# A change to a kernel

A Trainium2 kernel in raw Bass. Each change is traced through the code before it is run; then its result is given, and at the end why.

## The inputs

From the reference program:

~~~python
D_MODEL = 1024
BATCH = 1
SEQ = 512
DEPTH = 1
N_META = 16
HEAD_DIM = 64
SB_HEADS = D_MODEL // (2 * HEAD_DIM)
RW_HEADS = D_MODEL // (2 * HEAD_DIM)
SB_WIDTH = SB_HEADS * HEAD_DIM
RW_WIDTH = RW_HEADS * HEAD_DIM
DECAY_LORA = 64
AAA_LORA = 64
GATE_LORA = 128
RW_SHIFT_WIDTH = 3 * RW_WIDTH + DECAY_LORA + AAA_LORA + GATE_LORA
P_IN = 3 * SB_WIDTH + RW_SHIFT_WIDTH + 2 * D_MODEL
D_FF = -(-8 * D_MODEL // (3 * 256)) * 256
Q_BLOCK = 128
RMS_EPS = 1e-6
GN_EPS = 64e-5
kernel_name = 'hybrid_stickbreak_rwkv7_block'
_drawn_inputs = setup_inputs
def setup_inputs(seed: int = 0) -> dict:
    key = jax.random.key(seed)
    ks = jax.random.split(key, 26)
    nrm = lambda k, shape, s: jax.random.normal(k, shape, jnp.float32) * s
    L = DEPTH
    return {
        'x': nrm(ks[0], (BATCH, SEQ, D_MODEL), 1.0),
        'meta_tokens': nrm(ks[1], (N_META, D_MODEL), 1.0),
        'norm_mix_pre': 1.0 + nrm(ks[2], (L, D_MODEL), 0.05),
        'norm_mix_post': 1.0 + nrm(ks[3], (L, D_MODEL), 0.05),
        'w_in': nrm(ks[4], (L, D_MODEL, P_IN), D_MODEL ** -0.5),
        'rw_shift_mu': jax.random.uniform(ks[5], (L, RW_SHIFT_WIDTH), jnp.float32),
        'rw_decay_up': nrm(ks[6], (L, DECAY_LORA, RW_WIDTH), 0.5 * DECAY_LORA ** -0.5),
        'rw_decay_base': jax.random.uniform(ks[7], (L, RW_WIDTH), jnp.float32, -6.0, -1.0),
        'rw_aaa_up': nrm(ks[8], (L, AAA_LORA, RW_WIDTH), AAA_LORA ** -0.5),
        'rw_aaa_base': nrm(ks[9], (L, RW_WIDTH), 0.1),
        'rw_gate_up': nrm(ks[10], (L, GATE_LORA, RW_WIDTH), GATE_LORA ** -0.5),
        'rw_k_k': 0.85 + nrm(ks[11], (L, RW_WIDTH), 0.1),
        'rw_k_a': 1.0 + nrm(ks[12], (L, RW_WIDTH), 0.1),
        'rw_r_k': nrm(ks[13], (L, RW_HEADS, HEAD_DIM), 0.1),
        'rw_ln_gain': 1.0 + nrm(ks[14], (L, RW_WIDTH), 0.05),
        'rw_ln_bias': nrm(ks[15], (L, RW_WIDTH), 0.02),
        'w_branch_sb': nrm(ks[16], (L, SB_WIDTH, D_MODEL), SB_WIDTH ** -0.5),
        'w_branch_rw': nrm(ks[17], (L, RW_WIDTH, D_MODEL), RW_WIDTH ** -0.5),
        'w_out': nrm(ks[18], (L, D_MODEL, D_MODEL), D_MODEL ** -0.5),
        'norm_ffn_pre': 1.0 + nrm(ks[19], (L, D_MODEL), 0.05),
        'norm_ffn_post': 1.0 + nrm(ks[20], (L, D_MODEL), 0.05),
        'w_ffn_gate': nrm(ks[21], (L, D_MODEL, D_FF), D_MODEL ** -0.5),
        'w_ffn_up': nrm(ks[22], (L, D_MODEL, D_FF), D_MODEL ** -0.5),
        'w_ffn_down': nrm(ks[23], (L, D_FF, D_MODEL), D_FF ** -0.5),
    }
def setup_inputs(seed=0):
    import zlib
    import numpy as np
    out = dict(_drawn_inputs(seed))
    spreads = {}
    factors = {'rw_decay_up': 5.002, 'rw_aaa_base': 2.815, 'rw_ln_bias': 5.548}
    for name, (base, spread) in spreads.items():
        noise = np.random.default_rng([zlib.crc32(name.encode()), seed]).standard_normal(out[name].shape)
        drawn = base * np.exp(spread * noise) if base else spread * noise
        out[name] = __import__('jax').numpy.asarray(drawn.astype(out[name].dtype))
    for name, factor in factors.items():
        out[name] = (out[name] * factor).astype(out[name].dtype)
    return out
~~~

## The kernel

This version passes the check below. Parts that the changes do not touch are left out, as marked.

~~~python
from contextlib import ExitStack
import concourse.bass as bass
from concourse import mybir
F32 = mybir.dt.float32
F32R = mybir.dt.float32r
U8 = mybir.dt.uint8
ALU = mybir.AluOpType
ACT = mybir.ActivationFunctionType
P = 128
D = 1024
SEQ = 512
META = 16
T = META + SEQ
HALF = T // 2
KT = D // P
HD = 64
PAIRS = 4
C = 64
PAD = C - META
NC_ = 1 + SEQ // C
TP = NC_ * C
LEVELS = 6
DFF = 2816
FT = DFF // P
QB = SEQ // P
RMS_EPS = 1e-6
GN_EPS = 64e-5
DEC = 0.6065306597126334
BIG_Z = 40.0
N_ZERO = 9
HIDDEN = -1e30
SQ, SK, SV, RR, RK, RV, XWA, XG, GSB, GRW = 0, 4, 8, 12, 16, 20, 24, 25, 26, 34
V_MU, V_DB, V_AB, V_KK, V_KA, V_RK, V_LG, V_LB = 0, 14, 18, 22, 26, 30, 34, 38
NVEC = 42
K_ID, K_TRI, K_CTRI, K_BLK, K_BDS, K_LE, K_RST = 0, 128, 256, 384, 512, 640, 704
NK = K_RST + T
NB = LEVELS * P
RAW = 4
SPL = 2
BLOCKS = (4, 0, 1, 2, 3)
ORDER = [("xwa", XWA, 0), ("xg", XG, 0)]
# ... lines 42 to 44 left out
N_IN = len(ORDER)
AHEAD = 3
MERGE = []
for _j in range(KT + AHEAD):
    if _j >= AHEAD:
        MERGE += [("branch", _j - AHEAD)]
    if _j < KT:
        MERGE += [("gate_sb", _j), ("gate_rw", _j)]
U_MIX = N_IN
U_OUT = U_MIX + 3 * KT
U_FFN = U_OUT + KT
U_DOWN = U_FFN + 2 * FT
N_UNITS = U_DOWN + FT
N_FFN_LOOP = 2 * FT // RAW
assert U_FFN % SPL == 0 and 2 * FT % RAW == 0 and RAW % SPL == 0
PREP_PE = ["decay", "aaa", "norm"]
PREP_ACT = ["sig", "ksq", "aaa", "inc", "inv", "exc", "rnorm"]
PREP_DVE = ["csum", "max", "recip", "kkn", "a", "bneg", "b", "k_a", "kmod", "rk"]
PREP_POOL = ["csum_x", "kk", "chunk", "r", "k"]
INV_ITEMS = {"B": ([], [], [], ["b0", "b1"]),
# ... lines 65 to 68 left out
SEQ_ITEMS = {"K": ([], [], [], ["k0", "k1", "a0", "a1", "kh", "bh"]),
# ... lines 70 to 74 left out
ATT_ITEMS = {**{f"Q{_j}": ([f"Q{_j}"], [f"z{_j}"], [], [f"m{_j}"] if _j < 4 else []) for _j in range(5)},
# ... lines 76 to 82 left out
ITEMS = {"inv": INV_ITEMS, "seq": SEQ_ITEMS, "att": ATT_ITEMS}
POST_PE = ["mean0", "mean1", "var0", "var1", "gate0", "gate1"]
POST_ACT = ["sq0", "sq1", "sqrt0", "sqrt1", "hi0", "hi1"]
POST_DVE = ["centre0", "centre1", "var0", "recip0", "var1", "recip1"] + \
           ["norm0", "gain0", "norm1", "gain1", "out0", "out1"]
POST_POOL = ["bonus0", "bonus1", "lo0", "lo1"]
# ... lines 89 to 91 left out
TAIL_FFN = ["silu", "act", "hi", "lo"]
TAIL_2 = [f"{s}{b}" for b in range(QB) for s in ("ms", "rec")] + \
         [f"{s}{b}" for b in range(QB) for s in ("z", "res")]
FFN_AT = len(TAIL_1)
LAST_AT = FFN_AT + FT * len(TAIL_FFN)
def after(steps, n, step):
    return n * len(steps) + steps.index(step) + 1
def mixing_order():
# ... lines 100 to 112 left out
    rounds = half * (NC_ - 1) + len(inverse) + 2
    order = [("inv", 0, "B")]
    taken = 0
    for r in range(rounds):
# ... lines 117 to 123 left out
        lots = [[("inv", c, inverse[r - half * c]) for c in range(e, NC_, 2) if 0 <= r - half * c < len(inverse)]
                for e in range(2)] + [seq]
        for i, lot in enumerate(lots):
            order += lot
            upto = (3 * r + i + 1) * len(att) // (3 * rounds)
            order += att[taken:upto]
            taken = upto
    return order
MIXING = mixing_order()
MIX_PE, MIX_ACT, MIX_DVE, MIX_POOL = (
    [(kind, n, step) for kind, n, item in MIXING for step in ITEMS[kind][item][e]] for e in range(4))
def upto(steps, kind, n, step):
    return steps.index((kind, n, step)) + 1
def build(nc, x, meta, w_in, w_sb, w_rw, w_out, w_g, w_u, w_d, decay_up, aaa_up, gate_up,
          vecs, g_mix_pre, g_mix_post, g_ffn_pre, g_ffn_post, kf, kb, out):
    with ExitStack() as ctx:
        def sem(name):
            return ctx.enter_context(nc.semaphore(name))
# ... lines 142 to 144 left out
        def sb(name, shape, dt=F32):
            size = 1
            for n in shape[1:]:
                size *= n
            size *= 1 if dt == U8 else 4
            t = nc.alloc_sbuf_tensor_at(name, shape, dt, offset=cursor[0])
            cursor[0] += (size + 31) // 32 * 32
            assert cursor[0] <= end, (name, cursor[0], end)
            return t
        raw_at = cursor[0]
        raw = [sb(f"w_raw{i}", [P, 1024]) for i in range(RAW)]
        w_hi, w_lo, split_at = [], [], []
        for i in range(SPL):
            split_at.append(cursor[0])
            w_hi.append(sb(f"w_hi{i}", [P, 1024], F32R))
            w_lo.append(sb(f"w_lo{i}", [P, 1024], F32R))
        consts = sb("consts", [P, NK])
        bytes_ = sb("byte_masks", [P, NB], U8)
# ... lines 163 to 171 left out
        reset = consts[:, K_RST:K_RST + T]
        h_hi = sb("h_hi", [P, KT, T], F32R)
        h_lo = sb("h_lo", [P, KT, T], F32R)
        ffn_at = cursor[0]
        qT = sb("qT", [P, PAIRS, SEQ])
# ... lines 177 to 218 left out
        def bd(name):
            return sb(name, [P, PAIRS, P])
        def st(name):
            return sb(name, [P, PAIRS, C])
# ... lines 223 to 230 left out
        NS = 1280 + SEQ
# ... lines 232 to 242 left out
        cursor[0] = mix_at
        mg_hi = sb("merged_hi", [P, KT, SEQ], F32R)
        mg_lo = sb("merged_lo", [P, KT, SEQ], F32R)
        sig_t = [sb(f"sig_t{i}", [P, SEQ]) for i in range(2 * AHEAD)]
        mrg_t = [sb(f"merge_t{i}", [P, SEQ]) for i in range(2)]
# ... lines 248 to 264 left out
        act_at = cursor[0]
        act_hi = sb("act_hi", [P, FT, SEQ], F32R)
        act_lo = sb("act_lo", [P, FT, SEQ], F32R)
        ffn_t = [sb(f"ffn_t{i}", [P, SEQ]) for i in range(2)]
        ffn_u = [sb(f"ffn_u{i}", [P, SEQ]) for i in range(2)]
        cursor[0] = act_at
        ztok = [sb(f"z_tok{b}", [P, D]) for b in range(QB)]
        psum = ctx.enter_context(nc.psum_tensor("psum", [P, 8, 512], F32))
        def bank(b, n=512):
            return psum[:, b, 0:n]
        def both(b):
            return psum[:, b:b + 2, 0:HALF]
        def halves(ap):
            return ap.rearrange("p (a b) -> p a b", a=2)
        def quads(b, n):
            return psum[:, b, 0:PAIRS * n].rearrange("p (q n) -> p q n", q=PAIRS)
# ... lines 281 to 288 left out
        w_hi_done = sem("w_hi_done")
        w_split = sem("w_split")
        w_used = sem("w_used")
        n_sq = sem("norm_sq")
        n_dve = sem("norm_dve")
# ... lines 294 to 316 left out
        gate_out = sem("gate_out")
        mrg_dve = sem("merge_dve")
        mrg_hi = sem("merge_hi")
        tail_sq = sem("tail_sq")
        tail_rs = sem("tail_rs")
        tail_dve = sem("tail_dve")
        f_sig = sem("ffn_sig")
        n_rows = sem("norm_rows_free")
        stored = sem("stored")
        block = ctx.enter_context(nc.Block())
        def tile_of(w, f):
            return w[:, f * P:(f + 1) * P].rearrange("(k p) n -> p k n", p=P)
        def raw3(u, k=KT):
            return raw[u % RAW][:, 0:k * P].rearrange("p (k n) -> p k n", k=k)
        def load_unit(sp, u):
            if u >= RAW:
                sp.wait_ge(w_split, u - RAW + 1)
            if u < U_MIX:
                sp.dma_start(raw3(u), tile_of(w_in, ORDER[u][1])).then_inc(w_in_raw[u % RAW], 16)
            elif u < U_OUT:
                kind, j = MERGE[u - U_MIX]
                if kind == "branch":
                    half = KT // 2
                    sp.dma_start(raw3(u)[:, 0:half], tile_of(w_sb, j)).then_inc(w_in_raw[u % RAW], 16)
                    sp.dma_start(raw3(u)[:, half:KT], tile_of(w_rw, j)).then_inc(w_in_raw[u % RAW], 16)
                else:
                    f = (GSB if kind == "gate_sb" else GRW) + j
                    sp.dma_start(raw3(u), tile_of(w_in, f)).then_inc(w_in_raw[u % RAW], 16)
            elif u < U_FFN:
                k = u - U_OUT
                sp.dma_start(raw[u % RAW][:], w_out[k * P:(k + 1) * P, :]).then_inc(w_in_raw[u % RAW], 16)
            else:
                k = u - U_DOWN
                sp.dma_start(raw[u % RAW][:], w_d[k * P:(k + 1) * P, :]).then_inc(w_in_raw[u % RAW], 16)
        def landed(u):
            n = sum(1 + (U_MIX <= v < U_OUT and MERGE[v - U_MIX][0] == "branch")
                    for v in range(u % RAW, u + 1, RAW))
            return 16 * n
        def hi_unit(act, u):
            act.wait_ge(w_in_raw[u % RAW], landed(u))
            if u >= SPL:
                act.wait_ge(w_used, u - SPL + 1)
            nc.scalar.activation(w_hi[u % SPL][:], raw[u % RAW][:], ACT.Copy).then_inc(w_hi_done, 1)
        def lo_unit(dve, u):
            dve.wait_ge(w_hi_done, u + 1)
            nc.vector.tensor_sub(w_lo[u % SPL][:], raw[u % RAW][:],
                                 w_hi[u % SPL][:].bitcast(F32)).then_inc(w_split, 1)
        def products(u, w0, outs, xh, xl, kts, last=False):
            hi, lo = w_hi[u % SPL], w_lo[u % SPL]
            n = 0
            total = 3 * len(kts)
            for i, k in enumerate(kts):
                for w, xs in ((hi, xh), (hi, xl), (lo, xh)):
                    for o, (c0, c1) in outs:
                        mm = nc.tensor.matmul(o, w[:, (w0 + i) * P:(w0 + i + 1) * P], xs[:, k, c0:c1],
                                              start=(n == 0), stop=(n == total - 1))
                    n += 1
            return mm
        WIDTH = [SEQ - P * j for j in range(QB)] + [SEQ]
        OFF = [sum(WIDTH[:j]) for j in range(QB + 1)]
        KEYS = [(META + P * j, P) for j in range(QB)] + [(0, META)]
        PART = (slice(0, NS // 2), slice(NS // 2, NS))
        I0, I1 = (0, 2), (1, 3)
        S0, S1 = 4, 5
        CBANK, QBANK = 6, 7
        def cols(c):
            return slice(c * C, (c + 1) * C)
        def top(ap, h):
            return ap[h * C:(h + 1) * C, :, h * C:(h + 1) * C]
        def y_of(p):
            return ar[:, 0, p, C:TP]
        @block.sync
        def _(sp):
# ... lines 390 to 401 left out
            for u in range(2, U_FFN):
                if u == U_OUT + RAW:
                    sp.wait_ge(w_used, U_OUT)
                    for i, g in enumerate((g_mix_post, g_ffn_pre, g_ffn_post)):
                        sp.dma_start(grows[:, i, :], g.to_broadcast([P, D])).then_inc(rows_in, 16)
                    sp.dma_start(resid[:], x.rearrange("(b p) d -> p b d", p=P)).then_inc(resid_in, 16)
# ... lines 408 to 410 left out
            with sp.Fori(0, N_FFN_LOOP) as i:
                for s in range(RAW):
                    sp.wait_ge(w_split, i * RAW + (U_FFN + s - RAW + 1))
                    f = i * (RAW // 2) + s // 2
                    w = (w_g, w_u)[s % 2]
                    sl = (U_FFN + s) % RAW
                    sp.dma_start(raw[sl][:, :].rearrange("p (k n) -> p k n", k=KT),
                                 w.rearrange("(k p) n -> p k n", p=P)[:, :, bass.ds(f * P, P)]
                                 ).then_inc(w_in_raw[sl], 16)
            for u in range(U_DOWN, N_UNITS):
                load_unit(sp, u)
            for b in range(QB):
                sp.wait_ge(tail_dve, LAST_AT + TAIL_2.index(f"res{b}") + 1)
                sp.dma_start(out[b * P:(b + 1) * P, :], resid[:, b, :]).then_inc(stored, 16)
            sp.wait_ge(stored, 16 * QB)
        @block.gpsimd
        def _(pool):
# ... lines 428 to 435 left out
            for p in range(PAIRS):
# ... lines 437 to 441 left out
                pool.wait_ge(shifted, 2 + 3 * p + 2)
                g.tensor_scalar(kkn[:], kp[p % 2][:], vcol[:, V_KK + p:V_KK + p + 1], None,
                                ALU.mult).then_inc(prep_pool, 1)
                pool.wait_ge(prep_act, after(PREP_ACT, p, "inc"))
# ... lines 446 to 456 left out
            g.memset(zs[0][:, OFF[4]:NS], 0.0).then_inc(mix_zero, 1)
            pool.wait_ge(w_used, N_IN)
            g.memset(zs[1][:, OFF[4]:NS], 0.0).then_inc(mix_zero, 1)
            pool.wait_ge(mix_zero, N_ZERO)
# ... lines 461 to 494 left out
            for r in range(PAIRS // 2):
# ... lines 496 to 499 left out
                for q in range(2):
                    pool.wait_ge(post_act, after(POST_ACT, r, f"hi{q}"))
                    p = 2 * r + q
                    g.tensor_sub(orw_lo[:, p, :], yo[q][:], orw_hi[:, p, :].bitcast(F32)).then_inc(post_pool, 1)
        def late_items():
            gates = [m for m in MERGE if m[0] != "branch"][:2 * AHEAD]
            it = iter(range(2 * AHEAD))
            items = [("osb", 0)]
            for r in range(2):
                items += [("mean", r), ("unit", next(it)), ("var", r), ("unit", next(it)), ("gate", r),
                          ("unit", next(it))]
            return items + [("unit", i) for i in range(2 * AHEAD, len(MERGE))]
        LATE = late_items()
        def gate_no(i):
            kind, j = MERGE[i]
            return 2 * j + (kind == "gate_rw")
        def norm_cols(b):
            return (0, META) if b == 4 else (META + P * b, P)
        @block.scalar
        def _(act):
            s_ = nc.scalar
            def norm_hi(n, width, c0):
                for h in range(2):
                    act.wait_ge(n_tp, n + h + 1)
                    s_.activation(h_hi[:, 4 * h:4 * h + 4, c0:c0 + width], quads((n + h) % 4, width),
                                  ACT.Copy).then_inc(n_hi, 1)
            def square(i):
                b = BLOCKS[i]
                n = META if b == 4 else P
                act.wait_ge(x_in[b], 16)
                s_.activation(xn[b][0:n, :], xb[b][0:n, :], ACT.Square,
                              accum_out=small[0:n, b:b + 1]).then_inc(n_sq, 1)
            def root(i):
                b = BLOCKS[i]
                act.wait_ge(n_dve, 2 * i + 3)
                s_.activation(small[:, 24 + b:25 + b], small[:, 16 + b:17 + b], ACT.Sqrt).then_inc(n_rs, 1)
# ... lines 536 to 549 left out
            n_shift = 0
            for u, (kind, f, p) in enumerate(ORDER):
                act.wait_ge(w_used, u + 1)
                if u == 0:
                    act.wait_ge(edge, 9)
# ... lines 555 to 566 left out
                else:
                    s_.activation(qT[:, p, :], bank(2 * (u % 2)), ACT.Copy, scale=HD ** -0.5).then_inc(in_out, 1)
                if u + 2 != U_MIX + 1:
                    hi_unit(act, u + 2)
# ... lines 571 to 660 left out
            for kind, i in LATE:
# ... lines 662 to 678 left out
                if kind == "unit":
                    u = U_MIX + i
                    what, j = MERGE[i]
                    act.wait_ge(w_used, u + 1)
                    if what == "branch":
                        hi_unit(act, u + 2)
                        act.wait_ge(mrg_dve, 4 * j + 3)
                        s_.activation(mg_hi[:, j, :], mrg_t[0][:], ACT.Copy).then_inc(mrg_hi, 1)
                    else:
                        n = gate_no(i)
                        if j >= AHEAD:
                            act.wait_ge(mrg_dve, 4 * (j - AHEAD) + 2)
                        s_.activation(sig_t[n % (2 * AHEAD)][:], bank(n % 2), ACT.Sigmoid).then_inc(gate_out, 1)
                        hi_unit(act, u + 2)
            for k in range(KT):
                hi_unit(act, U_OUT + k + 2)
            def tail_squares(n):
                for b in range(QB):
                    s_.activation(ztok[b][:], psum[:, 2 * b:2 * b + 2, :], ACT.Square,
                                  accum_out=small[:, b:b + 1]).then_inc(tail_sq, 1)
            act.wait_ge(w_used, U_FFN)
            tail_squares(0)
            for b in range(QB):
                act.wait_ge(tail_dve, TAIL_1.index(f"rec{b}") + 1)
                s_.activation(small[:, 24 + b:25 + b], small[:, 16 + b:17 + b], ACT.Sqrt).then_inc(tail_rs, 1)
            for b in range(QB):
                act.wait_ge(tail_dve, TAIL_1.index(f"res{b}") + 1)
                s_.activation(ztok[b][:], resid[:, b, :], ACT.Square,
                              accum_out=small[:, b:b + 1]).then_inc(tail_sq, 1)
            for b in range(QB):
                act.wait_ge(tail_dve, TAIL_1.index(f"rec_f{b}") + 1)
                s_.activation(small[:, 24 + b:25 + b], small[:, 16 + b:17 + b], ACT.Sqrt).then_inc(tail_rs, 1)
            for b in range(QB):
                norm_hi(10 + 2 * b, P, P * b)
            with act.Fori(0, N_FFN_LOOP) as i:
                for s in range(RAW):
                    u0 = U_FFN + s
                    act.wait_ge(w_used, i * RAW + (u0 + 1))
                    if s % 2 == 0:
                        t = s // 2
                        act.wait_ge(tail_dve, i * (2 * len(TAIL_FFN)) + (FFN_AT + (t - 2) * len(TAIL_FFN) + 1))
                        s_.activation(ffn_t[t][:], bank(2 * t), ACT.Sigmoid).then_inc(f_sig, 1)
                    v = u0 + 2
                    act.wait_ge(w_in_raw[v % RAW], i * 16 + landed(v))
                    s_.activation(w_hi[v % SPL][:], raw[v % RAW][:], ACT.Copy).then_inc(w_hi_done, 1)
            for k in range(2, FT):
                hi_unit(act, U_DOWN + k)
            act.wait_ge(w_used, N_UNITS)
            tail_squares(1)
            for b in range(QB):
                act.wait_ge(tail_dve, LAST_AT + TAIL_2.index(f"rec{b}") + 1)
                s_.activation(small[:, 24 + b:25 + b], small[:, 16 + b:17 + b], ACT.Sqrt).then_inc(tail_rs, 1)
        @block.vector
        def _(dve):
            v_ = nc.vector
            def norm_lo(n, width, c0):
                for h in range(2):
                    dve.wait_ge(n_hi, n + h + 1)
                    v_.tensor_sub(h_lo[:, 4 * h:4 * h + 4, c0:c0 + width], quads((n + h) % 4, width),
                                  h_hi[:, 4 * h:4 * h + 4, c0:c0 + width].bitcast(F32)).then_inc(n_lo, 1)
            def mean(i):
                b = BLOCKS[i]
                dve.wait_ge(n_sq, i + 1)
                v_.tensor_scalar(small[:, 8 + b:9 + b], small[:, b:b + 1], 1.0 / D, RMS_EPS,
                                 ALU.mult, ALU.add).then_inc(n_dve, 1)
                dve.wait_ge(n_dve, 2 * i + 2)
                v_.reciprocal(small[:, 16 + b:17 + b], small[:, 8 + b:9 + b]).then_inc(n_dve, 1)
            v_.memset(small[:, 0:6], 1.0).then_inc(n_dve, 1)
            mean(0)
            for i, b in enumerate(BLOCKS):
                n = META if b == 4 else P
                if i + 1 < len(BLOCKS):
# ... lines 751 to 766 left out
            n_shift = 0
            for u, (kind, f, p) in enumerate(ORDER):
                if kind in ("xwa", "xg", "r", "k", "v"):
                    st = stage[n_shift % 3]
# ... lines 771 to 796 left out
                if q in range(PAIRS) and step == 1:
                    dve.wait_ge(prep_pe, after(PREP_PE, q, "norm"))
                    v_.tensor_scalar(halves(ksq[:]), both(4), 1e-24, None, ALU.max).then_inc(prep_dve, 1)
                    dve.wait_ge(prep_dve, after(PREP_DVE, q, "max"))
                    v_.reciprocal(rnorm[:], ksq[:]).then_inc(prep_dve, 1)
# ... lines 802 to 820 left out
            dve.wait_ge(mix_zero, N_ZERO)
            dve.wait_ge(w_split, U_MIX + 1)
            v_.tensor_copy(tri_r[:], consts[:, K_TRI:K_TRI + 2 * P]).then_inc(tri_ok, 1)
            def pairs_of(ap):
                return ap.unsqueeze(1).to_broadcast([P, PAIRS, ap.shape[1]])
            def twice(ap):
                return ap.unsqueeze(2).to_broadcast([P, PAIRS, 2, C])
            def bd4(ap):
                return ap.rearrange("p q (h n) -> p q h n", h=2)
            def mask4(ap):
                return ap.rearrange("p (h n) -> p h n", h=2).unsqueeze(1).to_broadcast([P, PAIRS, 2, C])
            for kind, n, s in MIXING:
# ... lines 833 to 862 left out
                if kind == "att" and s == "M":
# ... lines 864 to 867 left out
                    for i in (1, 0):
                        v_.tensor_scalar(sp_[:, PART[i]], zs[h % 2][:, PART[i]], BIG_Z, None,
                                         ALU.min).then_inc(mix_dve, 1)
                if kind == "att" and s[0] == "L":
# ... lines 872 to 874 left out
                if kind == "att" and s[0] == "H":
                    part = PART[int(s[1])]
                    dve.wait_ge(mix_dve, upto(MIX_DVE, "att", h, f"max{s[1]}"))
                    v_.tensor_copy(sp_hi[:, part], sp_[:, part]).then_inc(mix_dve, 1)
                    dve.wait_ge(mix_dve, upto(MIX_DVE, "att", h, f"hi{s[1]}"))
                    v_.tensor_sub(sp_lo[:, part], sp_[:, part], sp_hi[:, part].bitcast(F32)).then_inc(mix_dve, 1)
                if kind == "att" and s[0] == "C":
# ... lines 882 to 887 left out
            for kind, i in LATE:
                if kind == "osb":
                    lo_unit(dve, U_MIX + 1)
                if kind == "mean":
                    for q in range(2):
                        dve.wait_ge(post_pe, after(POST_PE, i, f"mean{q}"))
                        y = y_of(2 * i + q)
                        v_.scalar_tensor_tensor(y, bank(4 + q), -1.0 / HD, y, ALU.mult, ALU.add).then_inc(post_dve, 1)
                if kind == "var":
                    for q in range(2):
                        dve.wait_ge(post_pe, after(POST_PE, i, f"var{q}"))
                        if i:
                            dve.wait_ge(post_act, after(POST_ACT, i - 1, f"sqrt{q}"))
                        v_.tensor_scalar(yvar[q][:], bank(6 + q), 1.0 / HD, GN_EPS, ALU.mult, ALU.add).then_inc(post_dve, 1)
                        dve.wait_ge(post_dve, after(POST_DVE, i, f"var{q}"))
                        v_.reciprocal(yrec[q][:], yvar[q][:]).then_inc(post_dve, 1)
                if kind == "gate":
# ... lines 905 to 912 left out
                    for q in range(2):
                        p = 2 * i + q
                        dve.wait_ge(post_pool, after(POST_POOL, i, f"bonus{q}"))
                        dve.wait_ge(post_pe, after(POST_PE, i, f"gate{q}"))
                        v_.tensor_mul(yo[q][:], bank(4 + q), y_of(p)).then_inc(post_dve, 1)
                if kind == "unit":
                    u = U_MIX + i
                    what, j = MERGE[i]
                    lo_unit(dve, u + 2)
                    if what == "branch":
                        n = 2 * j
                        dve.wait_ge(w_used, u + 1)
                        dve.wait_ge(gate_out, n + 2)
                        if j:
                            dve.wait_ge(mrg_dve, 4 * j)
                        b = 2 + 2 * (j % 2)
                        v_.tensor_mul(mrg_t[0][:], bank(b), sig_t[n % (2 * AHEAD)][:]).then_inc(mrg_dve, 1)
                        v_.tensor_mul(mrg_t[1][:], bank(b + 1), sig_t[(n + 1) % (2 * AHEAD)][:]).then_inc(mrg_dve, 1)
                        dve.wait_ge(mrg_dve, 4 * j + 2)
                        v_.tensor_add(mrg_t[0][:], mrg_t[0][:], mrg_t[1][:]).then_inc(mrg_dve, 1)
                        dve.wait_ge(mrg_hi, j + 1)
                        v_.tensor_sub(mg_lo[:, j, :], mrg_t[0][:], mg_hi[:, j, :].bitcast(F32)).then_inc(mrg_dve, 1)
            for k in range(KT):
                lo_unit(dve, U_OUT + k + 2)
            def mean_square(at, steps, b, name, squares):
                dve.wait_ge(tail_sq, squares)
                v_.tensor_scalar(small[:, 8 + b:9 + b], small[:, b:b + 1], 1.0 / D, RMS_EPS,
                                 ALU.mult, ALU.add).then_inc(tail_dve, 1)
                dve.wait_ge(tail_dve, at + steps.index(f"ms{name}{b}") + 1)
                v_.reciprocal(small[:, 16 + b:17 + b], small[:, 8 + b:9 + b]).then_inc(tail_dve, 1)
            def add_normed(at, steps, b, row, roots):
                dve.wait_ge(tail_rs, roots)
                v_.scalar_tensor_tensor(ztok[b][:].rearrange("p (a n) -> p a n", a=2), psum[:, 2 * b:2 * b + 2, :],
                                        small[:, 24 + b:25 + b], grows[:, row, :].rearrange("p (a n) -> p a n", a=2),
                                        ALU.mult, ALU.mult).then_inc(tail_dve, 1)
                dve.wait_ge(tail_dve, at + steps.index(f"z{b}") + 1)
                v_.tensor_add(resid[:, b, :], resid[:, b, :], ztok[b][:]).then_inc(tail_dve, 1)
            for b in range(QB):
                mean_square(0, TAIL_1, b, "", b + 1)
# ... lines 952 to 957 left out
            for b in range(QB):
                dve.wait_ge(tail_rs, QB + b + 1)
                v_.scalar_tensor_tensor(ztok[b][:], resid[:, b, :], small[:, 24 + b:25 + b],
                                        grows[:, 1, :], ALU.mult, ALU.mult).then_inc(tail_dve, 1)
            for b in range(QB):
                norm_lo(10 + 2 * b, P, P * b)
            with dve.Fori(0, N_FFN_LOOP) as i:
                per = 2 * len(TAIL_FFN)
                for s in range(RAW):
                    u0 = U_FFN + s
                    v = u0 + 2
                    dve.wait_ge(w_hi_done, i * RAW + (v + 1))
                    v_.tensor_sub(w_lo[v % SPL][:], raw[v % RAW][:], w_hi[v % SPL][:].bitcast(F32)).then_inc(w_split, 1)
                    if s % 2 == 1:
                        t = s // 2
                        at = FFN_AT + t * len(TAIL_FFN)
                        dve.wait_ge(f_sig, i * 2 + (t + 1))
                        v_.tensor_mul(ffn_t[t][:], bank(2 * t), ffn_t[t][:]).then_inc(tail_dve, 1)
                        dve.wait_ge(tail_dve, i * per + (at + 1))
                        v_.tensor_mul(ffn_u[t][:], bank(2 * t + 1), ffn_t[t][:]).then_inc(tail_dve, 1)
                        dve.wait_ge(tail_dve, i * per + (at + 2))
                        tile = i * 2 + t
                        v_.tensor_scalar(act_hi[:, bass.ds(tile, 1), :], ffn_u[t][:].unsqueeze(1), 1.0, None,
                                         ALU.mult).then_inc(tail_dve, 1)
                        dve.wait_ge(tail_dve, i * per + (at + 3))
                        v_.tensor_tensor(act_lo[:, bass.ds(tile, 1), :], ffn_u[t][:].unsqueeze(1),
                                         act_hi[:, bass.ds(tile, 1), :].bitcast(F32),
                                         ALU.subtract).then_inc(tail_dve, 1)
            for k in range(2, FT):
                lo_unit(dve, U_DOWN + k)
            for b in range(QB):
                mean_square(LAST_AT, TAIL_2, b, "", 2 * QB + b + 1)
            for b in range(QB):
                add_normed(LAST_AT, TAIL_2, b, 2, 2 * QB + b + 1)
        @block.tensor
        def _(pe):
            t_ = nc.tensor
            def norm_transpose(n, src, width):
                for h in range(2):
                    if n + h >= 4:
                        pe.wait_ge(n_lo, n + h - 3)
                    for k in range(4):
                        f = (4 * h + k) * P
                        mm = t_.transpose(quads((n + h) % 4, width)[:, k, :], src[0:width, f:f + P],
                                          ident[0:width, 0:width])
                    mm.then_inc(n_tp, 1)
            pe.wait_ge(ident_in, 16)
            for i, b in enumerate(BLOCKS):
                pe.wait_ge(n_x, i + 1)
                norm_transpose(2 * i, xn[b][:, :], META if b == 4 else P)
            pe.wait_ge(vec_in, 16)
            t_.transpose(psum[:, 7, 0:NVEC], vrow[:], ident[0:NVEC, 0:NVEC]).then_inc(vec_tp, 1)
            pe.wait_ge(n_lo, 10)
            pe.wait_ge(vec_ok, 2)
            for u, (kind, f, p) in enumerate(ORDER):
                pe.wait_ge(w_split, u + 1)
                if u >= 2:
                    pe.wait_ge(in_out, u - 1)
                b = 2 * (u % 2)
                if kind == "sq":
                    outs = [(bank(b), (META, T))]
                else:
                    outs = [(bank(b, HALF), (0, HALF)), (bank(b + 1, HALF), (HALF, T))]
                products(u, 0, outs, h_hi, h_lo, range(KT)).then_inc(w_used, 1)
                q, step = divmod(u - 5, 4)
                hv = ((0, HALF), (HALF, T))
                if u == 2:
                    pe.wait_ge(const_in, 16 * 5)
                if q in range(PAIRS) and step == 0:
                    pe.wait_ge(lora_act, 1)
                    if q:
                        pe.wait_ge(prep_dve, after(PREP_DVE, q - 1, "max"))
                    for i, (c0, c1) in enumerate(hv):
                        mm = t_.matmul(bank(4 + i, HALF), lora[0:64, q * P:q * P + P], twx[0:64, c0:c1], start=True, stop=True)
                    mm.then_inc(prep_pe, 1)
                if q - 1 in range(PAIRS) and step == 0:
                    pe.wait_ge(prep_dve, after(PREP_DVE, q - 1, "rk"))
                    for i, (c0, c1) in enumerate(hv):
                        mm = t_.matmul(bank(6 + i, HALF), blk, rkp[:, c0:c1], start=True, stop=True)
                    mm.then_inc(bonus_pe, 1)
                if q in range(PAIRS) and step == 1:
                    if q:
                        pe.wait_ge(bonus_dve, q)
                    pe.wait_ge(shifted, 1)
                    for i, (c0, c1) in enumerate(hv):
                        mm = t_.matmul(bank(6 + i, HALF), lora[64:P, q * P:q * P + P], twx[64:P, c0:c1], start=True, stop=True)
                    mm.then_inc(prep_pe, 1)
                    pe.wait_ge(prep_act, after(PREP_ACT, q, "ksq"))
                    for i, (c0, c1) in enumerate(hv):
                        mm = t_.matmul(bank(4 + i, HALF), blk, ksq[:, c0:c1], start=True, stop=True)
                    mm.then_inc(prep_pe, 1)
                if 19 <= u < 23:
                    o = u - 19
# ... lines 1051 to 1055 left out
                    for b4 in range(QB):
                        t_.transpose(quads(4, P)[:, b4, :], vst[o % 2][:, META + P * b4:META + P * b4 + P], ident)
                    t_.transpose(psum[0:META, 5, 0:P], vst[o % 2][:, 0:META], ident).then_inc(v_tp, 1)
            pe.wait_ge(in_out, N_IN)
            pe.wait_ge(v_out, 2 * PAIRS)
# ... lines 1061 to 1063 left out
            def pairs(outs, terms):
                for p in range(PAIRS):
                    for i, (w, m) in enumerate(terms):
                        mm = t_.matmul(outs[:, p, :], w(p), m(p), start=(i == 0), stop=(i == len(terms) - 1))
                return mm
            def whole(t):
                return lambda p: t[:, p, :]
            LAST = LEVELS - 1
            pe.wait_ge(tri_ok, 1)
            for kind, n, s in MIXING:
                c = h = n
                e = c % 2
                at_c = lambda t: lambda p: t[:, p, cols(c)]
                a_and_r = lambda p: ar[:, :, p, cols(c)]
                if kind == "inv" and s == "A":
                    pe.wait_ge(mix_pool, upto(MIX_POOL, "inv", c, "b1"))
# ... lines 1080 to 1082 left out
                if kind == "inv" and s[0] == "R":
                    pe.wait_ge(mix_dve, upto(MIX_DVE, "inv", c, f"xt{s[1]}"))
                    for p in range(PAIRS):
                        mm = t_.transpose(quads(I1[e], P)[:, p, :], xt_bd[c % 3][:, p, :], ident)
                    mm.then_inc(mix_pe, 1)
                if kind == "inv" and s[0] == "W":
                    j = int(s[1])
# ... lines 1090 to 1096 left out
                if kind == "seq" and s in ("F", "T"):
                    if s == "F":
# ... lines 1099 to 1103 left out
                        if c:
                            pe.wait_ge(mix_dve, upto(MIX_DVE, "seq", c - 1, "s"))
                        turns = ((bt, S1),)
                    else:
                        pe.wait_ge(mix_dve, upto(MIX_DVE, "seq", c, "ark"))
                        turns = ((kt, S0), (vv, S1))
                    for src, bnk in turns:
                        if src is vv:
                            pe.wait_ge(mix_act, upto(MIX_ACT, "seq", c, "bh1"))
                        for p in range(PAIRS):
                            mm = t_.transpose(quads(bnk, P)[0:C, p, :], src[:, p, cols(c)], ident)
                        mm.then_inc(mix_pe, 1)
                if kind == "seq" and s == "Z":
                    pe.wait_ge(mix_act, upto(MIX_ACT, "seq", c, "kh1"))
# ... lines 1118 to 1123 left out
                if kind == "seq" and s == "S":
                    pe.wait_ge(mix_act, upto(MIX_ACT, "seq", c, "sa"))
                    r_c = lambda p: ar[:, 1, p, cols(c)]
                    pairs(quads(S0, C), [(whole(s_bd), r_c), (whole(v_bd), whole(ark)),
                                         (whole(sa_bd), whole(arb[c % 3]))]).then_inc(mix_pe, 1)
                    pairs(quads(S1, P), [(whole(bh_bd), whole(sa_bd)), (whole(kh_bd), whole(v_bd))]).then_inc(mix_pe, 1)
                if kind == "att":
                    hp, hr = h // 2, h % 2
                    rows = slice(hr * HD, (hr + 1) * HD)
                    if s[0] == "Q":
# ... lines 1134 to 1139 left out
                        elif h:
                            pe.wait_ge(mix_act, upto(MIX_ACT, "att", 0, "z4"))
                        t_.matmul(psum[0:kn, QBANK, 0:WIDTH[j]], kT[rows, hp, k0:k0 + kn],
                                  qT[rows, hp, SEQ - WIDTH[j]:SEQ], start=True, stop=True).then_inc(mix_pe, 1)
                    if s[0] == "C":
                        j = int(s[1])
                        ones_times = lambda rows, w, at, i, start, stop: [
                            t_.matmul(psum[0:rows, CBANK, SEQ - WIDTH[i]:SEQ], tri_r[0:rows, at:at + w],
                                      part[0:rows, OFF[i]:OFF[i] + WIDTH[i]], start=start and part is sp_hi,
                                      stop=stop and part is not sp_hi, skip_group_check=True)
                            for part in (sp_hi, sp_lo)][-1]
                        if j == 3:
                            pe.wait_ge(mix_dve, upto(MIX_DVE, "att", h, "lo1"))
                        else:
                            i = 0 if j == 4 else j + 1
                            pe.wait_ge(mix_dve, upto(MIX_DVE, "att", h, f"s{i}"))
                            ones_times(P, P, P, i, False, False)
                        kn = KEYS[j][1]
                        ones_times(kn, kn, 0, j, j == 3, j == 4).then_inc(mix_pe, 1)
                    if s == "O":
                        ps = psum[rows, QBANK, :]
                        z_h = zs[h % 2]
                        pe.wait_ge(mix_act, upto(MIX_ACT, "att", h, "wm"))
                        vc = slice(h * HD, (h + 1) * HD)
                        t_.matmul(ps, vmeta[:, vc], z_h[0:META, OFF[4]:NS], start=True, stop=False)
                        for j in range(QB):
                            mm = t_.matmul(ps[:, SEQ - WIDTH[j]:SEQ], vtok[:, j, vc], z_h[:, OFF[j]:OFF[j] + WIDTH[j]],
                                           start=False, stop=(j == QB - 1))
                        mm.then_inc(mix_pe, 1)
            for kind, i in LATE:
                if kind == "osb":
                    pe.wait_ge(mix_act, len(MIX_ACT))
                    pe.wait_ge(mix_dve, len(MIX_DVE))
                if kind == "mean":
                    for q in range(2):
                        if i:
                            pe.wait_ge(post_dve, after(POST_DVE, i - 1, f"out{q}"))
                        t_.matmul(bank(4 + q), blk, y_of(2 * i + q), start=True, stop=True).then_inc(post_pe, 1)
                if kind == "var":
                    for q in range(2):
                        pe.wait_ge(post_act, after(POST_ACT, i, f"sq{q}"))
                        t_.matmul(bank(6 + q), blk, ysq[q][:], start=True, stop=True).then_inc(post_pe, 1)
                if kind == "gate":
                    for q in range(2):
                        pe.wait_ge(post_dve, after(POST_DVE, i, f"centre{q}"))
                        f0 = (2 * i + q) * P
                        t_.matmul(bank(4 + q), gup[:, f0:f0 + P], sg[:, META:T], start=True, stop=True).then_inc(post_pe, 1)
                if kind == "unit":
                    u = U_MIX + i
                    what, j = MERGE[i]
                    pe.wait_ge(w_split, u + 1)
                    if what == "branch":
                        if j == 0:
                            pe.wait_ge(osb_l, 1)
                            pe.wait_ge(post_dve, 2 * len(POST_DVE))
                            pe.wait_ge(post_pool, 2 * len(POST_POOL))
                        if j >= 2:
                            pe.wait_ge(mrg_dve, 4 * (j - 2) + 2)
                        b = 2 + 2 * (j % 2)
                        products(u, 0, [(bank(b), (0, SEQ))], osb_hi, osb_lo, range(PAIRS))
                        products(u, PAIRS, [(bank(b + 1), (0, SEQ))], orw_hi, orw_lo, range(PAIRS)).then_inc(w_used, 1)
                    else:
                        n = gate_no(i)
                        if n >= 2:
                            pe.wait_ge(gate_out, n - 1)
                        products(u, 0, [(bank(n % 2), (META, T))], h_hi, h_lo, range(KT)).then_inc(w_used, 1)
            def token_major(u0, n, hi, lo):
                for k in range(n):
                    u = u0 + k
                    pe.wait_ge(w_split, u + 1)
                    passes = ((hi, w_hi[u % SPL]), (hi, w_lo[u % SPL]), (lo, w_hi[u % SPL]))
                    for b in range(QB):
                        for i, (xs, w) in enumerate(passes):
                            for h in range(2):
                                mm = t_.matmul(bank(2 * b + h), xs[:, k, P * b:P * b + P], w[:, 512 * h:512 * h + 512],
                                               start=(k == 0 and i == 0), stop=(k == n - 1 and i == 2))
                    mm.then_inc(w_used, 1)
            pe.wait_ge(mrg_dve, 4 * KT)
            pe.wait_ge(gate_out, 2 * KT)
            token_major(U_OUT, KT, mg_hi, mg_lo)
            for b in range(QB):
                pe.wait_ge(tail_dve, TAIL_1.index(f"xn{b}") + 1)
                norm_transpose(10 + 2 * b, ztok[b][:, :], P)
            pe.wait_ge(n_lo, 18)
            with pe.Fori(0, N_FFN_LOOP) as i:
                per = 2 * len(TAIL_FFN)
                for s in range(RAW):
                    u = U_FFN + s
                    t = s // 2
                    pe.wait_ge(w_split, i * RAW + (u + 1))
                    step = 1 + s % 2
                    pe.wait_ge(tail_dve, i * per + (FFN_AT + (t - 2) * len(TAIL_FFN) + step))
                    products(u, 0, [(bank(s), (0, SEQ))], h_hi, h_lo, range(KT)).then_inc(w_used, 1)
            pe.wait_ge(tail_dve, LAST_AT)
            token_major(U_DOWN, FT, act_hi, act_lo)
def tables():
    import numpy as np
    i = np.arange(P)
    row, col = i[:, None], i[None, :]
    f = np.zeros((P, NK), np.float32)
    f[:, K_ID:K_ID + P] = row == col
    f[:, K_TRI:K_TRI + P] = row >= col
    f[:, K_CTRI:K_CTRI + P] = row < col
    head = row // C == col // C
    f[:, K_BLK:K_BLK + P] = head
    f[:, K_BDS:K_BDS + P] = head & (row < col)
    s, t = i[:, None] % C, np.arange(C)[None, :]
    f[:, K_LE:K_LE + C] = s <= t
    f[:, K_RST:K_RST + T] = (np.arange(T)[None, :] + PAD) % C != 0
    b = np.zeros((P, NB), np.float32)
    for j in range(LEVELS):
        def joins(t, s):
            return (t >> (j + 1) == s >> (j + 1)) & (t >> j & 1 == 1) & (s >> j & 1 == 0)
        b[:, j * P:(j + 1) * P] = head & joins(col % C, row % C)
    return f, b
def kernel(**inputs):
    import numpy as np
    import concourse.bacc as bacc
    from concourse.bass_utils import run_bass_kernel_spmd
    a = {k: np.ascontiguousarray(v) for k, v in inputs.items()}
    vecs = np.concatenate([a[k].reshape(-1, P) for k in (
        "rw_shift_mu", "rw_decay_base", "rw_aaa_base", "rw_k_k", "rw_k_a", "rw_r_k", "rw_ln_gain", "rw_ln_bias")])
    kf, kb = tables()
    arrays = {
        "x": a["x"][0], "meta": a["meta_tokens"], "w_in": a["w_in"][0], "w_sb": a["w_branch_sb"][0],
        "w_rw": a["w_branch_rw"][0], "w_out": a["w_out"][0], "w_g": a["w_ffn_gate"][0],
        "w_u": a["w_ffn_up"][0], "w_d": a["w_ffn_down"][0], "decay_up": a["rw_decay_up"][0],
        "aaa_up": a["rw_aaa_up"][0], "gate_up": a["rw_gate_up"][0], "vecs": vecs,
        "g_mix_pre": a["norm_mix_pre"], "g_mix_post": a["norm_mix_post"],
        "g_ffn_pre": a["norm_ffn_pre"], "g_ffn_post": a["norm_ffn_post"], "kf": kf, "kb": kb,
    }
    nc = bacc.Bacc("TRN2", target_bir_lowering=False, num_devices=1)
    args = [nc.dram_tensor(f"in_{n}", v.shape, mybir.dt.from_np(v.dtype), kind="ExternalInput").ap()
            for n, v in arrays.items()]
    out = nc.dram_tensor("out", (SEQ, D), F32, kind="ExternalOutput").ap()
    build(nc, *args, out)
    r = run_bass_kernel_spmd(nc, [{f"in_{n}": np.ascontiguousarray(v) for n, v in arrays.items()}], core_ids=[0])
    return r.results[0]["out"].reshape(1, SEQ, D)
~~~

## The check

Each version is built for the chip and then run in the instruction-level simulator with its race detector on. The run must end, and the outputs must be finite and agree with the reference within bounds. A version can fail by a data race, a semaphore race, a deadlock, NaN or inf, wrong values, a read of memory that it has not written, or a refusal by the build. The simulator fills memory that was never written with NaN and refuses most reads of bytes that still belong to an earlier tile.

## Change 1, to the kernel above

~~~diff
--- before.py
+++ after.py
@@ -1203,20 +1203,32 @@
                         if n >= 2:
                             pe.wait_ge(gate_out, n - 1)
                         products(u, 0, [(bank(n % 2), (META, T))], h_hi, h_lo, range(KT)).then_inc(w_used, 1)
-            def token_major(u0, n, hi, lo):
-                for k in range(n):
-                    u = u0 + k
-                    pe.wait_ge(w_split, u + 1)
-                    passes = ((hi, w_hi[u % SPL]), (hi, w_lo[u % SPL]), (lo, w_hi[u % SPL]))
-                    for b in range(QB):
-                        for i, (xs, w) in enumerate(passes):
-                            for h in range(2):
-                                mm = t_.matmul(bank(2 * b + h), xs[:, k, P * b:P * b + P], w[:, 512 * h:512 * h + 512],
-                                               start=(k == 0 and i == 0), stop=(k == n - 1 and i == 2))
-                    mm.then_inc(w_used, 1)
-            pe.wait_ge(mrg_dve, 4 * KT)
+            def token_major(u0, n, hi, lo, early, late, before):
+                turns = [(k, b) for bs in (early, late) for k in range(2) for b in bs] + \
+                        [(k, b) for k in range(2, n) for b in (*early, *late)]
+                for k, b in turns:
+                    if b == early[0]:
+                        pe.wait_ge(w_split, u0 + k + 1)
+                    before(k, b)
+                    x_w = ((hi, w_hi[(u0 + k) % SPL]), (hi, w_lo[(u0 + k) % SPL]), (lo, w_hi[(u0 + k) % SPL]))
+                    for i, (xs, w) in enumerate(x_w):
+                        for h in range(2):
+                            mm = t_.matmul(bank(2 * b + h), xs[:, k, P * b:P * b + P], w[:, 512 * h:512 * h + 512],
+                                           start=(k == 0 and i == 0), stop=(k == n - 1 and i == 2))
+                    if b == late[-1]:
+                        mm.then_inc(w_used, 1)
+            def merged(k, b):
+                if b == 3:
+                    pe.wait_ge(mrg_dve, 4 * (k + 1))
+                if k == 0 and b in (1, 2):
+                    pe.wait_ge(mrg_dve, 4 * (KT - 3 + b) + 2)
+            def activated(k, b):
+                if k == 0 and b == 2:
+                    pe.wait_ge(tail_dve, FFN_AT + (FT - 2) * len(TAIL_FFN))
+                if k == 0 and b == 0:
+                    pe.wait_ge(tail_dve, LAST_AT)
             pe.wait_ge(gate_out, 2 * KT)
-            token_major(U_OUT, KT, mg_hi, mg_lo)
+            token_major(U_OUT, KT, mg_hi, mg_lo, (3, 0), (1, 2), merged)
             for b in range(QB):
                 pe.wait_ge(tail_dve, TAIL_1.index(f"xn{b}") + 1)
                 norm_transpose(10 + 2 * b, ztok[b][:, :], P)
@@ -1230,8 +1242,7 @@
                     step = 1 + s % 2
                     pe.wait_ge(tail_dve, i * per + (FFN_AT + (t - 2) * len(TAIL_FFN) + step))
                     products(u, 0, [(bank(s), (0, SEQ))], h_hi, h_lo, range(KT)).then_inc(w_used, 1)
-            pe.wait_ge(tail_dve, LAST_AT)
-            token_major(U_DOWN, FT, act_hi, act_lo)
+            token_major(U_DOWN, FT, act_hi, act_lo, (2, 3), (0, 1), activated)
 def tables():
     import numpy as np
     i = np.arange(P)
~~~

### Trace

1. Hunks in order.
 a. `token_major` gains `early, late, before`. It walks a list `turns` of (k, b), waits `w_split` only at `b == early[0]`, and increments `w_used` only at `b == late[-1]`. It touches `w_hi`, `w_lo` and all eight banks.
 b. The wait `mrg_dve, 4 * KT` is removed. `merged` waits on `mrg_dve` piecewise, over `mg_hi` and `mg_lo`.
 c. `activated` waits on `tail_dve` twice, over `act_hi` and `act_lo`.
 d. The first call is `(3, 0), (1, 2), merged`. The wait on `gate_out` stays.
 e. The wait `tail_dve, LAST_AT` before the second call is removed. That call is `(2, 3), (0, 1), activated`.

2. Turns of the first call, n = 8: (0,3) (0,0) (1,3) (1,0) (0,1) (0,2) (1,1) (1,2), then for k = 2..7 the blocks 3, 0, 1, 2. Each (k, b) occurs once, and each b meets k = 0 first and k = 7 last. `start=(k == 0 and i == 0)` therefore opens each bank once, and block b owns banks 2b and 2b+1 alone. The Trainium skill's PSUM page says that the first matmul's flag clears bits over its own 2 KiB bank, so eight open groups in eight banks do not disturb one another. Within a bank the order of the sum is unchanged.

3. Can a weight slot be overwritten before the late turns read it? Unit U_OUT is read at (0,3), (0,0), (0,1), (0,2). Unit U_OUT+1, in the other slot, is read at (1,3), (1,0), (1,1), (1,2). `hi_unit(U_OUT+2)` waits `w_used >= U_OUT+1`, which is posted at (0,2), the last read of unit U_OUT. `hi_unit(U_OUT+3)` waits for U_OUT+2, posted at (1,2). The low part of each follows its `w_hi_done`. The tensor engine page states that matmuls complete in program order, so each increment covers the earlier blocks. For k = 7 the increment comes at (7,2) and gives U_FFN. The slots are safe.

4. Are the weights split before they are read? k = 0 waits `w_split >= U_OUT+1` at (0,3), k = 1 waits U_OUT+2 at (1,3), and k = 5 waits U_OUT+6 at (5,3). The late turns follow on the same queue. Closed.

5. Is there a cycle, since (1,3) needs unit U_OUT+1 before `w_used` has passed U_OUT? The last branch has u = U_OUT-1. Scalar waits `w_used >= U_OUT` and calls `hi_unit(U_OUT+1)`, whose own wait is `w_used >= U_OUT`. Both are met by the branch products that PE issued before `token_major`. Vector runs `lo_unit(dve, u + 2)` from that. Unit U_OUT+2 needs (0,2), which needs mrg_dve 30, and Vector reaches 30 from `w_used`, `gate_out` and the earlier merge steps. No cycle.

6. Is the merged data ready? Tile k makes four `mrg_dve` increments, the fourth being the subtract into `mg_lo[:, j, :]`, which first waits `mrg_hi, j + 1`. So 4(k+1) covers both `mg_hi` and `mg_lo` of tile k. `merged` waits 4 at (0,3), 8 at (1,3), 12 at (2,3) and 32 at (7,3). The other blocks of that k follow on PE. Vector alone increments `mrg_dve`, so a given value names one set of increments. Waiting 4 after PE already waited 22 for branch 7 is harmless, and so is 12 after 30.

7. Are the banks of the first call free?
 - Banks 6 and 7 at (0,3): the last printed users are the `var` products, read by Vector into `yvar`. PE waited `post_dve, 2 * len(POST_DVE)` at branch 0. Branches use b = 2 + 2(j%2), banks 2 to 5 only.
 - Banks 0 and 1 at (0,0): Scalar sigmoids read them, and the kept `gate_out, 2 * KT` counts all 16.
 - Banks 2 and 3 at (0,1): branch 6 was last. The wait is 4·(8-3+1)+2 = 26, which is both multiplies of j = 6.
 - Banks 4 and 5 at (0,2): branch 7. The wait is 4·7+2 = 30, both multiplies of j = 7.
 While Vector reads banks 2 to 5, PE writes 6, 7, 0 and 1. The PSUM page says that different banks do not collide. No conflict.

8. Did the removed wait of 32 order anything else? The first `w_used` above U_OUT now follows mrg_dve 30 instead of 32. It gates `hi_unit` and unit loads, not `ztok`. `tail_squares(0)` waits `w_used >= U_FFN`, after (7,3) waited 32, so all merged writes precede the overwrite of any shared region. The `grows` and `resid` loads wait `w_used, U_OUT`, which is not moved. Lines 408 to 410 are left out, and nothing in the diff moves them.

9. Second call, n = 22: (0,2) (0,3) (1,2) (1,3) (0,0) (0,1) (1,0) (1,1), then 2, 3, 0, 1 for k = 2..21. At (0,2) the wait is FFN_AT + 20·4 = FFN_AT+80. The Fori makes 11 trips of 8 increments, so 80 is the end of trip 9, with tiles 0 to 19 complete in `act_hi` and `act_lo`. The four early turns read tiles 0 and 1 only.

10. Does the last trip still write what PE reads? With i = 10, `tile = i * 2 + t` is 20 and 21, other columns of dimension 1 than tiles 0 and 1. They are disjoint bytes at the executed addresses. Whether a checker would widen a register-held slice to the whole tensor is not shown; the index is concrete at run time.

11. Banks 4 to 7 at (0,2) and (0,3): the FFN products write `bank(s)`, s = 0..3, and the transposes use `% 4`. The last readers of 4 to 7 were `tail_squares(0)` and `add_normed` in the first tail; PE waited for `xn3` in the same tail, whose value stream derives from `resid`. Lines 952 to 957 are left out, but TAIL_1's `xn` steps come after a Scalar root of `resid`, hence after the reads for each b. Free.
 Banks 0 to 3 at (0,0) wait LAST_AT. All Sigmoid reads precede the `f_sig` counts that Vector awaited, and both of its bank multiplies are counted. Free. Tiles 20 and 21 are covered by this same wait.

12. Progress of the second call: (1,2) needs `w_split` U_DOWN+2. Trip 10 with s = 3 has v = U_FFN+45 = U_DOWN+1, whose Scalar copy waits w_used U_FFN+44, posted when the PE loop ends. Then Vector finishes and reaches LAST_AT without needing unit U_DOWN to be used. `hi_unit(U_DOWN+2)` waits for (0,1). No cycle. The final `w_used` at (21,1) is N_UNITS and follows blocks 2, 3 and 0, so `tail_squares(1)` may overwrite the act region through `ztok`.

13. Weighing: no fault was found. The riskiest new access is PE's (0,1) and (0,2) writes into banks that the merge multiplies read, closed by `pe.wait_ge(mrg_dve, 4 * (KT - 3 + b) + 2)`. Next is the early read of tiles 0 and 1 beside writes of 20 and 21, closed by the disjoint bytes of step 10. The forecast is a pass, with small doubt over how dynamic slices are checked.

Verdict before the run: it passes the check (chance of passing: 94 in 100).

### Result

The version passed the check.

## Why change 1 passed

A near version failed with a data race:

~~~text
PsumBankConflict: PSUM bank conflict (core 0): PE WRITE(psum) and the earlier DVE READ(psum) both use PSUM bank 2, partitions 0-31, and nothing orders them: the earlier instruction is DVE instruction #434 and engine PE is only synchronized with DVE instructions through #433.
Prior Instruction I-2815 : DVE TensorTensor wait:S[merge_dve]>=24 out=[dt.float32@merge_t0_150_set:[[512, 128], [1, 512]]] in=[dt.float32@psum_set+1024:[[4096, 128], [1, 512]], dt.float32@sig_t0_144_set:[[512, 128], [1, 512]]] op=AluOpType.mult  update:S[merge_dve]++1
[cut]
~~~

From that version to this one (the hunks that bear on the fault; one other is left out):

~~~diff
--- before.py
+++ after.py
@@ -1204,23 +1204,30 @@
                             pe.wait_ge(gate_out, n - 1)
                         products(u, 0, [(bank(n % 2), (META, T))], h_hi, h_lo, range(KT)).then_inc(w_used, 1)
-            def token_major(u0, n, hi, lo, order=range(QB), before=lambda k, b: None):
-                for k in range(n):
-                    u = u0 + k
-                    pe.wait_ge(w_split, u + 1)
-                    passes = ((hi, w_hi[u % SPL]), (hi, w_lo[u % SPL]), (lo, w_hi[u % SPL]))
-                    for b in order:
-                        before(k, b)
-                        for i, (xs, w) in enumerate(passes):
-                            for h in range(2):
-                                mm = t_.matmul(bank(2 * b + h), xs[:, k, P * b:P * b + P], w[:, 512 * h:512 * h + 512],
-                                               start=(k == 0 and i == 0), stop=(k == n - 1 and i == 2))
-                    mm.then_inc(w_used, 1)
+            def token_major(u0, n, hi, lo, early, late, before):
+                turns = [(k, b) for bs in (early, late) for k in range(2) for b in bs] + \
+                        [(k, b) for k in range(2, n) for b in (*early, *late)]
+                for k, b in turns:
+                    if b == early[0]:
+                        pe.wait_ge(w_split, u0 + k + 1)
+                    before(k, b)
+                    x_w = ((hi, w_hi[(u0 + k) % SPL]), (hi, w_lo[(u0 + k) % SPL]), (lo, w_hi[(u0 + k) % SPL]))
+                    for i, (xs, w) in enumerate(x_w):
+                        for h in range(2):
+                            mm = t_.matmul(bank(2 * b + h), xs[:, k, P * b:P * b + P], w[:, 512 * h:512 * h + 512],
+                                           start=(k == 0 and i == 0), stop=(k == n - 1 and i == 2))
+                    if b == late[-1]:
+                        mm.then_inc(w_used, 1)
             def merged(k, b):
                 if b == 3:
                     pe.wait_ge(mrg_dve, 4 * (k + 1))
+                if k == 0 and b in (1, 2):
+                    pe.wait_ge(mrg_dve, 4 * (KT - 3 + b) + 2)
+            def activated(k, b):
                 if k == 0 and b == 2:
-                    pe.wait_ge(mrg_dve, 4 * KT - 2)
+                    pe.wait_ge(tail_dve, FFN_AT + (FT - 2) * len(TAIL_FFN))
+                if k == 0 and b == 0:
+                    pe.wait_ge(tail_dve, LAST_AT)
             pe.wait_ge(gate_out, 2 * KT)
-            token_major(U_OUT, KT, mg_hi, mg_lo, (3, 0, 1, 2), merged)
+            token_major(U_OUT, KT, mg_hi, mg_lo, (3, 0), (1, 2), merged)
             for b in range(QB):
                 pe.wait_ge(tail_dve, TAIL_1.index(f"xn{b}") + 1)
~~~

The place the near version left open is block 1 at k = 0 of the first `token_major`. PE opens banks 2 and 3 there, and in the near version's order Vector may still be merging branch 6, which uses `b = 2 + 2 * (j % 2)` = 2. `pe.wait_ge(mrg_dve, 4 * (KT - 3 + b) + 2)` gives 26 for b = 1: counts 25 and 26 are the two multiplies of j = 6 that read banks 2 and 3. For b = 2 it gives 30, the multiplies of j = 7 on banks 4 and 5.

The near version's `merged` waited only for b == 3 (4 at k = 0) and for b == 2 (30). Block 1 came between them with no wait. The message names a TensorTensor multiply with `wait:S[merge_dve]>=24`, hence j = 6, reading `psum_set+1024`, bank 2. PE was ordered only through DVE #433, likely the `lo_unit` of U_OUT just before #434, which PE had awaited by `w_split`.

This version closes that place twice. Turn (1, 3) now comes before (0, 1) and waits `w_split` for U_OUT + 2. Vector posts that count in `lo_unit` of branch 7, after all the merge steps of branch 6, so the wait for 26 only makes that order explicit. Turn (0, 2) has no such second cover: the multiplies of j = 7 come after that `lo_unit`, and only the wait for 30 orders them before PE's writes to banks 4 and 5.

The kernel before the change was protected by `pe.wait_ge(mrg_dve, 4 * KT)` before the first product. The deciding rule comes from the message and the PSUM page: two engines must not be on one bank and quadrant unordered. The second call's turns are closed by FFN_AT + 80 and by LAST_AT.

On a chip. No chip run of this version is shown, and a pass in the simulator leaves that open.

The trace in hindsight. The forecast was right. Step 7 decided it: its values 26 and 30, recounted, are the second multiplies of j = 6 and j = 7, and the near version had no wait that covered the first. Steps 7 and 13 miss that at (0,1) the `w_split` wait of (1,3) already orders branch 6, so the wait for 26 is redundant in this order and the tighter access is (0,2). The weight slot counts in steps 3 and 12 also recount: U_OUT+1 is posted at (0,2), and the last trip's v is U_DOWN+1. Step 11 rested on left-out lines for `xn3` and the last readers of banks 4 to 7; the pass shows no conflict there in the simulator. The doubt in step 10, whether a register-held slice is widened over tiles 0 and 1, produced no report in this run.

To carry over. When one wait before a loop over PSUM banks is split into waits per block, list for each block's first write the last reader of its two banks and check that the semaphore value awaited counts that read; a wait placed on a later block does not cover an earlier one.
